# A change to a kernel

A Trainium2 kernel in raw Bass. Each change is traced through the code before it is run; then its result is given, and at the end why.

## The inputs

From the reference program:

~~~python
D_MODEL = 2048
BATCH = 1
SEQ = 256
DEPTH = 1
MIX_WIDTH = D_MODEL
ATT_HEADS = 8
ATT_HEAD_DIM = (MIX_WIDTH // 2) // ATT_HEADS
ATT_WIDTH = ATT_HEADS * ATT_HEAD_DIM
DILATED_CONFIGS = ((128, 1), (512, 4), (2048, 16))
RET_HEADS = 8
RET_V_DIM = (MIX_WIDTH - ATT_WIDTH) // RET_HEADS
RET_K_DIM = RET_V_DIM // 2
RET_QK_WIDTH = RET_HEADS * RET_K_DIM
RET_WIDTH = RET_HEADS * RET_V_DIM
RET_CHUNK = 128
IN_WIDTHS = (ATT_WIDTH, ATT_WIDTH, ATT_WIDTH, RET_QK_WIDTH, RET_QK_WIDTH, RET_WIDTH, RET_WIDTH)
IN_WIDTH = sum(IN_WIDTHS)
IN_SPLITS = tuple(int(i) for i in np.cumsum(IN_WIDTHS)[:-1])
D_FF = ((8 * D_MODEL // 3 + 255) // 256) * 256
N_ADA = 9
EPS = 1e-6
kernel_name = 'hybrid_dilated_attn_retention_macaron_adaln'
_drawn_inputs = setup_inputs
def setup_inputs(seed: int = 0) -> dict:
    key = jax.random.key(seed)
    ks = jax.random.split(key, 16)
    D = D_MODEL
    f32 = jnp.float32
    def nrm(k, shape, scale):
        return jax.random.normal(k, shape, f32) * scale
    def gain(k):
        return 1.0 + 0.01 * jax.random.normal(k, (DEPTH, D), f32)
    return {
        'x': jax.random.normal(ks[0], (BATCH, SEQ, D), f32),
        'c': jax.random.normal(ks[1], (BATCH, D), f32),
        'w_ada': nrm(ks[2], (DEPTH, D, N_ADA * D), 0.5 * D ** -0.5),
        'b_ada': nrm(ks[3], (DEPTH, N_ADA * D), 0.01),
        'g_ffn1': gain(ks[4]),
        'w1_gate': nrm(ks[5], (DEPTH, D, D_FF), D ** -0.5),
        'w1_up': nrm(ks[6], (DEPTH, D, D_FF), D ** -0.5),
        'w1_down': nrm(ks[7], (DEPTH, D_FF, D), D_FF ** -0.5),
        'g_mix': gain(ks[8]),
        'w_in': nrm(ks[9], (DEPTH, D, IN_WIDTH), D ** -0.5),
        'w_out': nrm(ks[10], (DEPTH, MIX_WIDTH, D), MIX_WIDTH ** -0.5),
        'g_ffn2': gain(ks[11]),
        'w2_gate': nrm(ks[12], (DEPTH, D, D_FF), D ** -0.5),
        'w2_up': nrm(ks[13], (DEPTH, D, D_FF), D ** -0.5),
        'w2_down': nrm(ks[14], (DEPTH, D_FF, D), D_FF ** -0.5),
        'g_final': 1.0 + 0.01 * jax.random.normal(ks[15], (D,), f32),
    }
def setup_inputs(seed=0):
    import zlib
    import numpy as np
    out = dict(_drawn_inputs(seed))
    spreads = {}
    factors = {'b_ada': 5.944, 'g_ffn1': 8.0, 'g_mix': 8.0, 'g_ffn2': 8.0, 'g_final': 5.49}
    for name, (base, spread) in spreads.items():
        noise = np.random.default_rng([zlib.crc32(name.encode()), seed]).standard_normal(out[name].shape)
        drawn = base * np.exp(spread * noise) if base else spread * noise
        out[name] = __import__('jax').numpy.asarray(drawn.astype(out[name].dtype))
    for name, factor in factors.items():
        out[name] = (out[name] * factor).astype(out[name].dtype)
    return out
~~~

## The kernel

This version passes the check below. Parts that the changes do not touch are left out, as marked.

~~~python
from contextlib import ExitStack
import numpy as np
import concourse.bass as bass
import concourse.mybir as mybir
F32 = mybir.dt.float32
F32R = mybir.dt.float32r
BF16 = mybir.dt.bfloat16
ALU = mybir.AluOpType
ACT = mybir.ActivationFunctionType
AX = mybir.AxisListType
P = 128
T = 256
D = 2048
DT = D // P
FF = 5632
GW = 512
NT = GW // P
KC = 2
CH = KC * GW
RING = 4
HEADS = 8
# ... lines 22 to 26 left out
NEG = -1.0e30
BODIES = FF // GW
FA = 6
# ... lines 30 to 62 stand in the diff
                at += 2 * SLICES
            tiles = (bodies - (0 if bodies == FA else FA)) * NT
            for q in range(4):
                add(DOWN, q % 2, tiles // KC, at, column=q)
                at += tiles // KC
        if f == 0:
# ... lines 69 to 73 left out
            for q in range(4):
                add(OUT, q % 2, SLICES, at, column=q)
                at += SLICES
            marks["ffn2"] = at
# ... lines 78 to 86 stand in the diff
QUARTERS = ((0, 0), (0, 1), (1, 0), (1, 1), (0, 2), (1, 2), (0, 3), (1, 3))
UNITS = ((0, 0, 2), (0, 2, 2), (0, 4, 4), (1, 0, 2), (1, 2, 2), (1, 4, 4), (0, 8, 4), (1, 8, 4), (0, 12, 4), (1, 12, 4))
NU = len(UNITS)
FREED = {q: max(i for i, (t, k, _) in enumerate(UNITS) if QUARTERS.index((t, k // 4)) == q - 4) + 1 for q in range(4, 8)}
HEADS_FROM = MARKS["in"] + 35
ROT_AT = (MARKS["in"] + 57, MARKS["in"] + 65)
# ... lines 93 to 99 stand in the diff
    for (c0, n0), (c1, n1) in zip(ADA_PACE, ADA_PACE[1:]):
        at += [c0 + (c1 - c0) * (i + 1) // (n1 - n0) - 1 for i in range(n1 - n0)]
# ... lines 102 to 107 stand in the diff
    table = {}
    def put(chunk, *stages):
        table.setdefault(chunk, []).extend(stages)
# ... lines 111 to 130 left out
    for layer, v in enumerate(GATES):
        put(vector_done(v) + 1, ("gate_col", layer))
    for n in (1, 2):
        put(NORM_AT[n] - 4, ("mod_scale", n))
    res = 0
# ... lines 136 to 147 stand in the diff
            put(e, ("in_keep", g.n))
        else:
            n = next((n for n, c in NORM_AT.items() if c - 4 * g.count < e <= c), None)
            if e not in NORM_AT.values():
                put(e, ("residual", res))
                if n is not None:
                    put(e, ("squares", 4 * n + g.column))
                    if n == 3:
                        put(e + 2, ("final_gain", g.column))
                    if g.column == 2:
                        put(e + 2, ("partial", n))
# ... lines 159 to 164 stand in the diff
        put(h0 + 3 * h + 1, ("scores", h), ("mask", h))
        put(h0 + 3 * h + 2, ("exp", h))
        put(h0 + 3 * h + 3, ("probs", h))
# ... lines 168 to 193 left out
def ring():
    extra = {NORM_AT[n] + 1 + i: RING + i for n in (1, 2) for i in range(2)}
    slot, before, user, turn = [], [], {}, 0
    for c in range(CHUNKS):
        if c in extra:
            at = extra[c]
        else:
            at, turn = turn % RING, turn + 1
        slot.append(at)
        before.append(user.get(at))
        user[at] = c
# ... lines 205 to 225 stand in the diff
                pending = i // 4 - 1
                order.append(("scale", pending))
    return order
# ... lines 229 to 233 left out
def tables():
# ... lines 235 to 237 left out
    at = np.arange(T, dtype=np.float32).reshape(2, P).T[:, :, None]
# ... lines 239 to 242 left out
    count = sum(((dist >= 0) & (dist <= window) & (dist % dilation == 0)).astype(float)
# ... lines 244 to 250 left out
def build(nc, x_in, c_in, w_ada, b_ada, gains_in, g_final, w_all, table_in_hbm, out_t):
    with ExitStack() as ctx:
        def sb(name, shape, dt=F32):
            return ctx.enter_context(nc.sbuf_tensor(name, shape, dt))
        def sem(name):
            return ctx.enter_context(nc.semaphore(name))
# ... lines 257 to 259 left out
        low = (nc.sbuf_base + 31) // 32 * 32
        sb("stationary", [P, HID_BYTES // 4])
        xsp = sb("x_split", [P, DT, 2 * T], F32R)
        whi = sb("w_hi", [P, RING, CH], F32R)
        wlo = sb("w_lo", [P, RING, CH], F32R)
        xs = sb("residual", [P, 2, D])
# ... lines 266 to 271 left out
        ada = sb("ada", [P, 9 * DT])
        gain = sb("gains", [P, 3, DT])
        scl = sb("mod_scale", [P, DT])
# ... lines 275 to 277 left out
        gate_col = sb("gate_col", [P, DT])
# ... lines 279 to 282 left out
        root = sb("root", [P, 2])
# ... lines 284 to 293 left out
        araw = nc.alloc_sbuf_tensor_at("ada_raw", [P, LATE, D], F32, offset=late_at)
        whx = nc.alloc_sbuf_tensor_at("w_hi_ahead", [P, 2, CH], F32R, offset=late_at)
        wlx = nc.alloc_sbuf_tensor_at("w_lo_ahead", [P, 2, CH], F32R, offset=late_at + 2 * CH * 4)
        hid = nc.alloc_sbuf_tensor_at("hidden", [P, FA * NT, 2 * T], F32R, offset=low)
        proj = nc.alloc_sbuf_tensor_at("projections", [P, MIX_IN // P, T], F32, offset=low)
# ... lines 299 to 304 stand in the diff
            tb[name] = tab[:, at:at + n]
            at += n
        ident, eps, cos, sin = tb["ident"], tb["eps"], tb["cos"], tb["sin"]
        mask, count = tb["mask"], tb["count"]
        junk = s0[:, :].bitcast(BF16)
        c_in_sem = sem("c_in")
        ident_in = sem("ident_in")
        const_in = sem("const_in")
# ... lines 313 to 319 stand in the diff
        raw_in = [sem(f"raw_in{i}") for i in range(RING)]
        early_in = [sem(f"early_in{i}") for i in range(EARLY)]
        ada_in = [sem(f"ada_in{i}") for i in range(LATE)]
# ... lines 323 to 325 left out
        w_free = sem("w_free")
        ada_step = sem("ada_step")
# ... lines 328 to 330 left out
        silu_ready = sem("silu_ready")
        hid_f32 = sem("hid_f32")
        hid_turned = sem("hid_turned")
        hid_hi = sem("hid_hi")
        hid_ready = sem("hid_ready")
# ... lines 336 to 342 left out
        mod_hi = sem("mod_hi")
# ... lines 344 to 348 left out
        xt_kept = sem("xt_kept")
        mod_f32 = sem("mod_f32")
# ... lines 351 to 378 left out
        def hid_tiles(b):
            n = b % BODIES
            first = NT * (n if n < FA else n - FA)
            return slice(first, first + NT)
        def hid_buf(b):
# ... lines 384 to 401 stand in the diff
            return (s1, s2)[q % 2]
        def w_parts(c):
            at = SLOT[c]
# ... lines 405 to 411 left out
        def turned(u):
            t, k, count = UNITS[u]
            return ps[:, 4 + QUARTERS.index((t, k // 4)) % 4, k % 4 * P:(k % 4 + count) * P]
        def plain_unit(u):
            t, k, count = UNITS[u]
# ... lines 417 to 423 left out
        def plain(j):
            return s3[:, 512 * (j % 2):512 * (j % 2) + 512]
# ... lines 426 to 432 left out
        def turned_pair(n):
            first, second = (AQ + n, AK + n) if n < HEADS else (RQ + n - HEADS, RK + n - HEADS)
# ... lines 435 to 440 left out
        def _(sp):
            def w_chunk(c):
                if c >= RING:
                    sp.wait_ge(lo_ready, c - RING + 1)
                sp.dma_start(raw[:, c % RING, :], w_all[c]).then_inc(raw_in[c % RING], 16)
            def early_tile(i):
                if i >= EARLY:
                    sp.wait_ge(ada_step, i - EARLY + 1)
                sp.dma_start(ada_early[:, i % EARLY, :], w_ada[i]).then_inc(early_in[i % EARLY], 16)
# ... lines 450 to 463 stand in the diff
            sp.dma_start(c_col[:, :], c_in).then_inc(c_in_sem, 16)
            sp.dma_start(tab[:, 0:EARLY_COLS], table_in_hbm[:, 0:EARLY_COLS]).then_inc(ident_in, 16)
# ... lines 466 to 482 stand in the diff
                at = ADA_AT[i] + 8
                for n in (1, 2):
                    if ADA_AT[i] < NORM_AT[n] < ADA_AT[i + LATE]:
                        at = NORM_AT[n] + 12
                late.setdefault(at, []).append(ADA_EARLY + i + LATE)
            stores = {vector_done(v) + 8: layer for layer, v in enumerate(GATES)}
            loads = {max(vector_done(v) + 11, (0, MARKS["in"] + 8, MARKS["ffn2"] + 8)[layer]): layer
# ... lines 490 to 496 stand in the diff
                        sp.wait_ge(w_free, c - 12 + 3)
                    late_tile(i)
                if c in stores:
                    gate_store(stores[c])
# ... lines 501 to 507 stand in the diff
                    sp.dma_start(c_row[:, :], g_final.to_broadcast([P, D])).then_inc(final_in, 16)
            half = 2 * GW
            for t in range(2):
                sp.wait_ge(out_act, t + 1)
                sp.dma_start(out_t[:, t, 0:half], xs[:, t, 0:half]).then_inc(out_stored, 16)
                sp.wait_ge(out_dve, t + 1)
                sp.dma_start(out_t[:, t, half:], xs[:, t, half:]).then_inc(out_stored, 16)
            sp.wait_ge(out_stored, 64)
        @block.scalar
        def _(act):
            def w_hi(c):
                act.wait_ge(raw_in[c % RING], 16 * (c // RING + 1))
                if BEFORE[c] is not None:
                    act.wait_ge(w_free, BEFORE[c] + 1)
                if SLOT[c] >= RING:
# ... lines 523 to 543 stand in the diff
                for t in range(2):
                    ins = nc.scalar.copy(proj[:, g.tile0:g.tile0 + NT, t * P:t * P + P],
                                         ps[:, 2 * g.side + t, :].rearrange("p (n i) -> p n i", i=P))
                ins.then_inc(in_kept, 1)
            def squares(m):
# ... lines 549 to 562 left out
            def take_root(m):
# ... lines 564 to 566 left out
                nc.scalar.activation(root[:, t:t + 1], ssq[:, t, 3:4], ACT.Sqrt, bias=part[:, t:t + 1],
                                     scale=1.0 / D).then_inc(root_ready, 1)
# ... lines 569 to 574 left out
            def keep_x(j):
                act.wait_ge(xt_done, j + 1)
                nc.scalar.copy(xnt[:, 2 * j:2 * j + 2, :], by_tile(j, 2)).then_inc(xt_kept, 1)
            def modulate_first(j):
                act.wait_ge(const_in, 32)
                act.wait_ge(scl_ready, j + 1)
                act.wait_ge(xt_kept, j + 1)
                if j >= 2:
                    act.wait_ge(mod_ready, j - 1)
                for t, k in enumerate((2 * j, 2 * j + 1)):
# ... lines 585 to 590 stand in the diff
                n, u = m
                t, k0, tiles = UNITS[u]
                act.wait_ge(scl_ready, SLICES + n)
                act.wait_ge(xt_done, unit_count((n, max(i for i, (half, k, _) in enumerate(UNITS) if (half, k // 4) == (t, k0 // 4)))))
                act.wait_ge(mod_ready, last_before(n, u))
                for i in range(tiles):
                    k = k0 + i
                    ins = nc.scalar.activation(plain_unit(u)[:, i * P:i * P + P], turned(u)[:, i * P:i * P + P], ACT.Identity,
                                               scale=scl[:, k:k + 1], bias=ada[:, 3 * n * DT + k:3 * n * DT + k + 1])
                ins.then_inc(mod_f32, 1)
            def final(t):
                act.wait_ge(rinv_ready, 6 + t)
                act.wait_ge(gained, 2)
                nc.scalar.activation(xs[:, t, 0:2 * GW], xs[:, t, 0:2 * GW], ACT.Copy, scale=rinv[:, t:t + 1]).then_inc(out_act, 1)
            def keep_qk(n):
                act.wait_ge(qk_turned, n + 1)
                nc.scalar.copy(turned_pair(n), ps[:, 7, :].rearrange("p (n t) -> p n t", t=T)).then_inc(qk_kept, 1)
# ... lines 608 to 612 left out
            def keep_p(h):
# ... lines 614 to 616 left out
                nc.scalar.copy(att_buf(s1, h), ps[:, 5, 0:3 * P]).then_inc(pt_kept, 1)
            def att_hi(h):
                act.wait_ge(ao_done, h + 1)
                nc.scalar.copy(y_split(h)[0], ps[:, 6, 0:T]).then_inc(y_hi, 1)
            def keep_o(h):
                act.wait_ge(ro_done, h + 1)
                nc.scalar.copy(proj[:, RV + h, :], ps[:, 5, 0:T]).then_inc(ro_kept, 1)
# ... lines 624 to 627 left out
            def silu_g(half):
                act.wait_ge(in_kept, len(IN_GROUPS) - 1 + half)
                g = proj[:, RG + 4 * half:RG + 4 * half + 4, :]
                nc.scalar.activation(g, g, ACT.Silu).then_inc(g_silu, 1)
# ... lines 632 to 638 stand in the diff
            nc.scalar.activation(c_col[:, :], c_col[:, :], ACT.Silu).then_inc(c_col_ready, 1)
            act.wait_ge(ident_in, 16)
            warm_root(0)
            act.wait_ge(c_turned, 1)
            nc.scalar.copy(c_row[:, 0:D // 2], ps[:, 4:6, :].rearrange("p b n -> p (b n)")).then_inc(c_ready, 1)
            for t in range(2):
                act.wait_ge(x_in_sem[t], 16)
# ... lines 646 to 648 left out
            nc.scalar.activation(root[:, :], ssq[:, :, 0], ACT.Sqrt, bias=eps[:, 0:1], scale=1.0 / D).then_inc(root_ready, 1)
            act.wait_ge(rinv_ready, 1)
            normed_first(0)
            normed_first(1)
            keep_x(0)
# ... lines 654 to 682 stand in the diff
                    if name in stage:
                        stage[name](n)
        @block.vector
        def _(dve):
            steps = [0]
            def then(ins):
                steps[0] += 1
                ins.then_inc(dve_step, 1)
                dve.wait_ge(dve_step, steps[0])
            def w_lo(c):
                dve.wait_ge(hi_ready, c + 1)
                hi, lo = w_parts(c)
                nc.vector.tensor_tensor(lo, raw[:, c % RING, :], hi.bitcast(F32), ALU.subtract).then_inc(lo_ready, 1)
            def ada_tile(i):
                if i < ADA_EARLY:
                    dve.wait_ge(early_in[i % EARLY], 16 * (i // EARLY + 1))
# ... lines 699 to 705 stand in the diff
                nc.vector.tensor_tensor_reduce(junk, src, c_row[:, :], 1.0, ada[:, m:m + 1], ALU.mult, ALU.add,
                                               ada[:, m:m + 1]).then_inc(ada_step, 1)
            def set_gate(layer):
                v = GATES[layer]
                dve.wait_ge(ada_step, max(i for i, m in enumerate(ADA_ORDER) if m // DT == v) + 1)
                if layer > 0:
                    dve.wait_ge(gate_out, 16 * layer)
                nc.vector.tensor_scalar(gate_col[:, :], ada[:, v * DT:v * DT + DT], (0.5, 1.0, 0.5)[layer], None,
                                        ALU.mult).then_inc(gate_ready, 1)
            def mod_scale(n, tiles=slice(0, DT), done=None):
                v = 3 * n + 1
# ... lines 717 to 740 stand in the diff
                cols = slice(GW * g.column, GW * g.column + GW)
                dve.wait_ge(w_free, g.last + 1)
                dve.wait_ge(gate_in, 16 * (1 if r < 8 else 2 if r < 12 else 3))
                if r > 0:
                    dve.wait_ge(res_step, 2 * r)
                for t in range(2):
                    ins = nc.vector.tensor_tensor(s1[:, t * GW:t * GW + GW], ps[:, 2 * g.side + t, :], gate_row[:, cols],
# ... lines 748 to 750 left out
                for t in range(2):
                    nc.vector.tensor_tensor(xs[:, t, cols], xs[:, t, cols], s1[:, t * GW:t * GW + GW],
                                            ALU.add).then_inc(res_step, 1)
            def tail_residual(m):
# ... lines 755 to 759 left out
                else:
                    dve.wait_ge(w_free, g.last + 1)
                dve.wait_ge(res_step, 2 * r + t)
                part_sum = s1[:, t * GW:t * GW + GW]
                ins = nc.vector.tensor_tensor(part_sum, ps[:, 2 * g.side + t, :], gate_row[:, cols], ALU.mult)
# ... lines 765 to 770 left out
            def partial(n):
                dve.wait_ge(sq_ready, 5 * n)
                then(nc.vector.tensor_reduce(total[:, :], ssq[:, :, 0:3], AX.X, ALU.add))
                nc.vector.tensor_scalar(part[:, :], total[:, :], 1.0 / D, EPS, ALU.mult, ALU.add).then_inc(part_ready, 1)
            def inverse(m):
# ... lines 776 to 780 left out
            def final_gain(q):
# ... lines 782 to 784 left out
                for t in range(2):
                    ins = nc.vector.tensor_tensor(xs[:, t, cols], xs[:, t, cols], c_row[:, cols], ALU.mult)
                ins.then_inc(gained, 1)
            def final(t):
# ... lines 789 to 794 left out
                nc.vector.tensor_scalar(x, x, rinv[:, t:t + 1], None, ALU.mult).then_inc(out_dve, 1)
            def normed(m):
                n, (t, q) = m[0], QUARTERS[m[1]]
                if q >= 2:
                    last = max(u for u, (half, k, _) in enumerate(UNITS) if half == t and k // 4 == q - 2)
                    dve.wait_ge(xt_done, unit_count((n, last)))
# ... lines 801 to 808 stand in the diff
                t, k, tiles = UNITS[m[1]]
                y = plain_unit(m[1]).rearrange("p (n t) -> p n t", t=P)
                hi = xsp[:, k:k + tiles, t * P:t * P + P]
                lo = xsp[:, k:k + tiles, T + t * P:T + t * P + P]
                dve.wait_ge(mod_f32, unit_count(m))
                then(nc.vector.tensor_copy(hi, y))
                nc.vector.tensor_tensor(lo, y, hi.bitcast(F32), ALU.subtract).then_inc(mod_ready, 1)
            def mask_scores(h):
# ... lines 817 to 819 left out
                else:
                    dve.wait_ge(ada_step, ada_done(HEADS_FROM + 1))
                e = att_buf(s0, h)
                nc.vector.scalar_tensor_tensor(out=e, in0=ps[:, 4, 0:3 * P], scalar=ATT_SCALE, in1=mask,
                                               op0=ALU.mult, op1=ALU.add).then_inc(sc_masked, 1)
# ... lines 825 to 827 left out
                nc.vector.tensor_scalar(nmx[:, h % 2, :], mx[:, h % 2, :], -1.0, None, ALU.mult).then_inc(max_ready, 1)
# ... lines 829 to 857 left out
            def decayed(h):
# ... lines 859 to 863 left out
                nc.vector.tensor_tensor(a[:, T:T + P], ps[:, 4, T:T + P], dec[:, 0:P], ALU.mult).then_inc(ra_kept, 1)
# ... lines 865 to 880 left out
            def gated(h):
                dve.wait_ge(g_silu, h // 4 + 1)
                g = proj[:, RG + h, :]
                nc.vector.tensor_tensor(g, proj[:, RV + h, :], g, ALU.mult).then_inc(y_ret, 1)
            def ret_lo(p):
# ... lines 886 to 892 stand in the diff
                     "std": inverse_var, "norm_o": norm_o, "gated": gated, "split_ret": ret_lo}
            dve.wait_ge(c_turned, 2)
            nc.vector.tensor_copy(c_row[:, D // 2:], ps[:, 6:8, :].rearrange("p b n -> p (b n)")).then_inc(c_ready, 1)
            dve.wait_ge(c_ready, 2)
            dve.wait_ge(const_in, 32)
            for kind, n in OPENING:
                if kind == "ada":
                    ada_tile(n)
                elif kind == "inverse":
                    dve.wait_ge(root_ready, 1)
                    nc.vector.reciprocal(rinv[:, :], root[:, :]).then_inc(rinv_ready, 1)
                elif kind == "w":
                    w_lo(n)
                elif kind == "scale":
# ... lines 907 to 913 stand in the diff
                if c + RING < CHUNKS:
                    w_lo(c + RING)
        @block.tensor
        def _(pe):
            def product_chunk(c, x, k0, bank, first, last, tokens=(0, 1)):
                whole, rest = w_parts(c)
                for k in range(k0, k0 + KC):
                    at = (k - k0) * GW
                    hi, lo = whole[:, at:at + GW], rest[:, at:at + GW]
                    for t in tokens:
                        x_hi, x_lo = x(k, t)
                        o = ps[:, bank + t, :]
                        nc.tensor.matmul(o, x_hi, hi, start=(first and k == k0), stop=False, skip_group_check=True)
                        nc.tensor.matmul(o, x_hi, lo, start=False, stop=False, skip_group_check=True)
                        ins = nc.tensor.matmul(o, x_lo, hi, start=False, stop=(last and k == k0 + KC - 1), skip_group_check=True)
                if 1 in tokens:
                    ins.then_inc(w_free, 1)
                return ins
# ... lines 932 to 936 left out
            def banks_free(g):
                if g.kind == GATE:
                    pe.wait_ge(silu_ready, g.n + 1)
                elif g.kind == UP:
                    pe.wait_ge(hid_f32, g.n + 1)
                elif g.kind == IN:
                    pe.wait_ge(in_kept, g.n + 1)
                else:
                    pe.wait_ge(res_free, RES_GROUPS.index(g) + 1)
# ... lines 946 to 957 stand in the diff
                ins.then_inc(hid_turned, 1)
            def turn_x(j):
                pe.wait_ge(xn_ready, j // 2 + 1)
                x = scaled(j // 2)
                for k in (2 * j, 2 * j + 1):
                    for t in range(2):
                        ins = nc.tensor.transpose(ps[:, j, k % 2 * T + t * P:k % 2 * T + t * P + P],
                                                  x[:, t * GW + k % 4 * P:t * GW + k % 4 * P + P], ident)
                ins.then_inc(xt_done, 1)
            def turn_unit(n, u):
                t, k, tiles = UNITS[u]
                quarter = QUARTERS.index((t, k // 4))
                pe.wait_ge(xn_ready, xn_count(n, t, k // 4))
                if quarter >= 4:
                    pe.wait_ge(mod_f32, SLICES + NU * (n - 1) + FREED[quarter])
# ... lines 973 to 977 left out
            def turn_qk(n):
                if n < HEADS:
                    pe.wait_ge(in_kept, AK // NT + n // NT + 1)
# ... lines 981 to 984 left out
                pair = turned_pair(n)
# ... lines 986 to 1015 left out
            def ret_scores(h):
# ... lines 1017 to 1024 left out
                nc.tensor.matmul(ps[:, 4, T:T + P], k[:, P:T], q[:, P:T], start=True, stop=True).then_inc(ra_done, 1)
            def ret_out(h):
                pe.wait_ge(ra_kept, h + 1)
                pe.wait_ge(in_kept, RV // NT + h // NT + 1)
# ... lines 1029 to 1035 left out
                nc.tensor.matmul(ps[:, 5, P:T], a[:, T:T + P], v[:, P:T], start=False, stop=True).then_inc(ro_done, 1)
            def turn_y(p):
# ... lines 1038 to 1044 left out
                for i in range(2):
                    for t in range(2):
                        ins = nc.tensor.transpose(by_tile(y_bank(p), 2)[:, i, t * P:t * P + P],
                                                  proj[:, RG + 2 * p + i, t * P:t * P + P], ident)
                ins.then_inc(y_turned, 1)
# ... lines 1050 to 1056 stand in the diff
                        before = RES_GROUPS.index(g) // 4
                        done = (0, FA, None, BODIES, BODIES + FA)[before]
                        pe.wait_ge(hid_ready, done + i // 2 + 1)
                    return halves(hid)
                elif g.kind == OUT:
                    if g.column == 0:
                        pe.wait_ge(y_ready, 2 * i + 2 if i < 4 else HEADS + i - 3)
# ... lines 1064 to 1079 stand in the diff
            def tail(g, n):
                for t in range(2):
                    for i in range(g.count - TAIL, g.count):
                        if t == 0:
                            pe.wait_ge(lo_ready, g.chunks[i] + 1)
# ... lines 1085 to 1091 left out
            def head(g, n):
                banks_free(g.ahead)
                for t in range(2):
                    for i in range(TAIL):
                        if t == 0:
                            pe.wait_ge(lo_ready, g.first + i + 1)
# ... lines 1098 to 1102 left out
                        if (t, 2 * i) in [unit[:2] for unit in UNITS]:
                            pe.wait_ge(mod_ready, unit_count((n, [unit[:2] for unit in UNITS].index((t, 2 * i)))))
# ... lines 1105 to 1107 left out
            pe.wait_ge(ident_in, 16)
            pe.wait_ge(c_col_ready, 1)
            for k in range(DT):
# ... lines 1111 to 1125 stand in the diff
                    start = TAIL
# ... lines 1127 to 1133 stand in the diff
                    tail(g, norm + 1)
RES_AT = {1: 4, 2: 8, 3: 16}
TAIL_NUMBER = {7: 1, 11: 2, 19: 3}
def chunks(w):
# ... lines 1138 to 1141 left out
def weights_in_order(w1_gate, w1_up, w1_down, w_in, w_out, w2_gate, w2_up, w2_down):
# ... lines 1143 to 1146 left out
    for g in GROUPS:
        if g.kind in (GATE, UP):
            part = ffn[g.n // BODIES][0 if g.kind == GATE else 1][g.n % BODIES]
        elif g.kind == DOWN:
            first = downs // 4 % 2 * (FA * NT // KC)
# ... lines 1152 to 1157 left out
def ada_in_order(w):
    w = w.T.reshape(9, D, D)
    tiles = [w[v].reshape(P, DT, D).transpose(1, 0, 2) if v in GATES else w[v].reshape(DT, P, D) for v in range(9)]
# ... lines 1161 to 1187 left out
~~~

## The check

Each version is built for the chip and then run in the instruction-level simulator with its race detector on. The run must end, and the outputs must be finite and agree with the reference within bounds. A version can fail by a data race, a semaphore race, a deadlock, NaN or inf, wrong values, a read of memory that it has not written, or a refusal by the build. The simulator fills memory that was never written with NaN and refuses most reads of bytes that still belong to an earlier tile.

## Change 1, to the kernel above

~~~diff
--- before.py
+++ after.py
@@ -30,33 +30,40 @@
 EARLY = 4
 LATE = 2
 SLICES = DT // KC
-FIRST = 4
-PART = 4
+SET = 4
 GATES = (2, 5, 8)
 AQ, AK, AV, RQ, RK, RV, RG = 0, 8, 16, 24, 28, 32, 40
 class Group:
-    def __init__(self, kind, n, side, chunks, ahead=None, tile0=0, column=0):
+    def __init__(self, kind, n, side, chunks, ahead=None, tile0=0, column=0, parted=0, early_side=None):
         self.kind, self.n, self.side, self.chunks, self.count = kind, n, side, list(chunks), len(chunks)
         self.first, self.last = self.chunks[0], self.chunks[-1]
         self.ahead, self.tile0, self.column = ahead, tile0, column
+        self.parted, self.early_side = parted, early_side
 GATE, UP, DOWN, IN, OUT = "gate", "up", "down", "in", "out"
+EARLY_STEPS = ([(8, 0), (9, 0), (10, 0), (11, 0), (4, 0), (5, 0), (10, 1), (11, 1), (6, 0), (7, 0)]
+               + [(g, s) for s in (1, 2) for g in range(4, 8)])
+STEPS = EARLY_STEPS + [(g, s) for s in range(SLICES) for g in range(SET)]
 def plan():
-    groups, held, at = [], {}, 0
+    groups, held = [], {}
     numbers = {GATE: 0, UP: 0, DOWN: 0, IN: 0, OUT: 0}
-    def add(kind, side, count, first, tile0=0, column=0, chunks=None):
-        g = Group(kind, numbers[kind], side, chunks or range(first, first + count), held.get(side), tile0, column)
+    def add(kind, side, count, first, tile0=0, column=0, early=(), early_side=None):
+        g = Group(kind, numbers[kind], side, [*early, *range(first, first + count)], held.get(side), tile0, column,
+                  len(early), early_side)
         numbers[kind] += 1
         held[side] = g
         groups.append(g)
-    start, middle = FIRST * PART, FIRST * (PART + SLICES)
-    for i in range(FIRST):
-        add((GATE, UP)[i % 2], i, 0, 0, chunks=range(start + i, middle, FIRST))
-    at = 2 * FIRST * SLICES
-    for i in range(FIRST):
-        add((GATE, UP)[i % 2], i, 0, 0, chunks=[*range(i, start, FIRST), *range(middle + i, at, FIRST)])
+    at = len(STEPS)
+    for i in range(3 * SET):
+        early = [c for c, (g, _) in enumerate(STEPS) if g == i]
+        if i < SET:
+            add((GATE, UP)[i % 2], i, 0, 0, early=early)
+            groups[-1].parted = 0
+        else:
+            add((GATE, UP)[i % 2], i % 2, SLICES - len(early), at, early=early, early_side=i % SET)
+            at += SLICES - len(early)
     marks = {}
     for f in range(2):
-        for first, bodies in ((FIRST if f == 0 else 0, FA), (FA, BODIES)):
+        for first, bodies in ((FA if f == 0 else 0, FA), (FA, BODIES)):
             for b in range(first, bodies):
                 add(GATE, 0, SLICES, at)
                 add(UP, 1, SLICES, at + SLICES)
@@ -78,9 +85,10 @@
     marks["end"] = at
     return groups, marks
 GROUPS, MARKS = plan()
-WHOLE, PARTED, LATER = GROUPS[:FIRST], GROUPS[FIRST:2 * FIRST], GROUPS[2 * FIRST:]
-OPEN_END = 2 * FIRST * SLICES
-ADA_FROM = FIRST * (PART + SLICES) - RING
+WHOLE, PARTED, LATER = GROUPS[:SET], GROUPS[SET:3 * SET], GROUPS[SET:]
+ASIDE = sorted(PARTED, key=lambda g: g.chunks[g.parted - 1])
+OPEN_END = len(STEPS)
+OPEN_W = OPEN_END - 2
 CHUNKS = MARKS["end"]
 NORM_AT = {1: MARKS["in"] - 1, 2: MARKS["ffn2"] - 1, 3: CHUNKS - 1}
 TAIL = 4
@@ -93,7 +101,7 @@
 RET_FROM = MARKS["in"] + 71
 ADA_ORDER = ([16 * v + k for s in range(SLICES) for v in (1, 0) for k in (2 * s, 2 * s + 1)]
              + [16 * v + k for v in (2, 4, 3, 5, 7, 6, 8) for k in range(DT)])
-ADA_PACE = ((ADA_FROM, 0), (MARKS["in"] - 8, 82), (MARKS["in"] + 6, 82), (MARKS["in"] + 33, 91),
+ADA_PACE = ((OPEN_W, 0), (MARKS["in"] - 8, 82), (MARKS["in"] + 6, 82), (MARKS["in"] + 33, 91),
             (MARKS["out"], 91), (MARKS["out"] + 20, 96), (MARKS["ffn2"] + 10, 96), (MARKS["ffn2"] + 78, 112))
 def ada_chunks():
     at = []
@@ -102,6 +110,8 @@
     return at
 ADA_AT = ada_chunks()
 ADA_EARLY = SLICES * 4
+LOW_UNTIL = PARTED[5].last - 8
+ADA_LOW = sum(at <= LOW_UNTIL for at in ADA_AT)
 def vector_done(v):
     return ADA_AT[max(i for i, m in enumerate(ADA_ORDER) if m // DT == v) - ADA_EARLY]
 def schedule():
@@ -136,12 +146,10 @@
     for g in GROUPS:
         e = g.last
         if g.kind == GATE:
-            if g in PARTED:
-                put(e, ("gate_sum", g.n))
             put(e, ("silu", g.n))
         elif g.kind == UP:
             put(e, ("product", g.n))
-            turn = e + 2 if g.n >= FIRST else OPEN_END + 2 + 2 * g.n
+            turn = e + 2 if g not in WHOLE else OPEN_END + 2 * g.n
             put(turn, ("turn_hid", g.n))
             put(turn + 1, ("hid_lo", g.n))
         elif g.kind == IN:
@@ -159,6 +167,8 @@
             else:
                 boundary(n, res)
             res += 1
+    for i, g in enumerate(PARTED):
+        put(g.ahead.last + (0 if g.kind == GATE else 2), ("restore", i))
     h0 = HEADS_FROM
     for h in range(HEADS):
         put(h0 + 3 * h, ("turn_qk", h))
@@ -205,21 +215,16 @@
     return slot, before
 SLOT, BEFORE = ring()
 def opening():
-    order = [("ada", 0), ("ada", 1), ("inverse", 0), ("ada", 2), ("ada", 3), ("scale", 0), ("w", 0), ("low", 0)]
-    order += [("w", 1), ("ada", 4), ("w", 2), ("ada", 5), ("w", 3), ("ada", 6), ("w", 4), ("w", 5), ("ada", 7), ("scale", 1),
-              ("w", 6), ("low", 1), ("w", 7)]
-    for s in range(2, PART):
-        i = 4 * s
-        order += [("ada", i), ("ada", i + 1), ("ada", i + 2), ("w", i), ("w", i + 1), ("ada", i + 3), ("scale", s),
-                  ("w", i + 2), ("low", s), ("w", i + 3)]
-    i, start, end = 4 * PART, FIRST * PART, ADA_FROM
-    pending = None
-    for c in range(start, end):
+    order = [("ada", 0), ("ada", 1), ("ada", 2), ("inverse", 0), ("ada", 3), ("scale", 0), ("w", 0), ("low", 0)]
+    order += [("w", 1), ("ada", 4), ("w", 2), ("ada", 5), ("w", 3), ("ada", 6), ("w", 4), ("ada", 7), ("scale", 1)]
+    i, pending = 8, 1
+    first, last = 5, OPEN_W - 4
+    for c in range(first, OPEN_W):
         order.append(("w", c))
         if pending is not None:
             order.append(("low", pending))
             pending = None
-        if i < 4 * SLICES and (c - start) * 16 // 26 >= i - 4 * PART:
+        while i < ADA_EARLY and (c - first) * (ADA_EARLY - 8) >= (i - 7) * (last - first):
             order.append(("ada", i))
             i += 1
             if i % 4 == 0:
@@ -299,6 +304,7 @@
         proj_r = nc.alloc_sbuf_tensor_at("projections_split", [P, MIX_IN // P, T], F32R, offset=low)
         ada_early = nc.alloc_sbuf_tensor_at("ada_early", [P, EARLY, D], F32, offset=low)
         xnt = nc.alloc_sbuf_tensor_at("x_turned", [P, DT, T], F32, offset=low + EARLY * D * 4)
+        ada_low = nc.alloc_sbuf_tensor_at("ada_raw_low", [P, LATE, D], F32, offset=low + EARLY * D * 4)
         ps = ctx.enter_context(nc.psum_tensor("banks", [P, 8, 512], F32))
         tb, at = {}, 0
         for name, n in TABLE:
@@ -313,7 +319,7 @@
         c_col_ready = sem("c_col_ready")
         c_turned = sem("c_turned")
         set_aside = sem("set_aside")
-        gate_summed = sem("gate_summed")
+        restored = sem("restored")
         table_in = sem("table_in")
         final_in = sem("final_in")
         x_in_sem = [sem(f"x_in{t}") for t in range(2)]
@@ -384,18 +390,15 @@
             return (s1, s2)[b % 2]
         def by_tile(bank, n):
             return ps[:, bank:bank + (n + 1) // 2, :].rearrange("p b (n t) -> p (b n) t", t=T)
-        def hid_bank(b):
-            return 6 if b in (1, 3) else 4
-        def aside(g):
-            at = (g.n - PARTED[0].n) * 2 * GW
-            if g.kind == GATE:
+        def aside(i):
+            at = i % 2 * 2 * GW
+            if i < 4:
+                return araw[:, i // 2, at:at + 2 * GW]
+            if i < 6:
                 return gate_row[:, at:at + 2 * GW]
             return tab[:, EARLY_COLS + at:EARLY_COLS + at + 2 * GW]
         def group(kind, n):
             return next(g for g in GROUPS if g.kind == kind and g.n == n)
-        def hid_source(b):
-            g = group(GATE, b)
-            return aside(g) if g in PARTED else hid_buf(b)[:, :]
         def both(buf):
             return buf.rearrange("p (b n) -> p b n", b=2)
         def scaled(q):
@@ -450,14 +453,21 @@
             def late_tile(i):
                 if i - ADA_EARLY >= LATE:
                     sp.wait_ge(ada_step, i - LATE + 1)
-                sp.dma_start(araw[:, i % LATE, :], w_ada[i]).then_inc(ada_in[i % LATE], 16)
+                else:
+                    sp.wait_ge(mod_f32, SLICES)
+                if i < ADA_EARLY + ADA_LOW:
+                    place = ada_low
+                else:
+                    sp.wait_ge(restored, 4)
+                    place = araw
+                sp.dma_start(place[:, i % LATE, :], w_ada[i]).then_inc(ada_in[i % LATE], 16)
             def gate_store(layer):
                 sp.wait_ge(gate_ready, layer + 1)
                 sp.dma_start(gate_hbm[layer].rearrange("(p j) -> p j", j=DT), gate_col[:, :]).then_inc(gate_out, 16)
             def gate_load(layer):
                 sp.wait_ge(gate_out, 16 * layer + 16)
                 if layer == 0:
-                    sp.wait_ge(hid_turned, FIRST)
+                    sp.wait_ge(restored, 6)
                 else:
                     sp.wait_ge(res_free, (8, 12)[layer - 1])
                 sp.dma_start(gate_row[:, :], gate_hbm[layer:layer + 1].to_broadcast([P, D])).then_inc(gate_in, 16)
@@ -466,17 +476,15 @@
             early_tile(0)
             sp.dma_start(ada[:, :], b_ada).then_inc(const_in, 16)
             sp.dma_start(gain[:, :, :], gains_in).then_inc(const_in, 16)
-            sp.dma_start(xs[:, 0, :], x_in[:, 0, :]).then_inc(x_in_sem[0], 16)
             early_tile(1)
-            sp.dma_start(xs[:, 1, :], x_in[:, 1, :]).then_inc(x_in_sem[1], 16)
-            for i in range(2, EARLY):
-                early_tile(i)
-            for c in range(RING):
-                w_chunk(c)
+            early_tile(2)
+            for t in range(2):
+                sp.dma_start(xs[:, t, :], x_in[:, t, :]).then_inc(x_in_sem[t], 16)
+            early_tile(3)
             for kind, n in OPENING:
                 if kind == "ada" and n >= EARLY:
                     early_tile(n)
-                elif kind == "w" and n >= RING:
+                elif kind == "w":
                     w_chunk(n)
             late = {}
             for i in range(len(ADA_AT) - LATE):
@@ -490,7 +498,7 @@
                      for layer, v in enumerate(GATES)}
             for i in range(LATE):
                 late_tile(ADA_EARLY + i)
-            for c in range(ADA_FROM, CHUNKS):
+            for c in range(OPEN_W, CHUNKS):
                 w_chunk(c)
                 for i in late.get(c, ()):
                     if c - 12 in (NORM_AT[1], NORM_AT[2]):
@@ -501,7 +509,7 @@
                 if c in loads:
                     gate_load(loads[c])
                 if c == OPEN_END + 16:
-                    sp.wait_ge(hid_f32, FIRST)
+                    sp.wait_ge(restored, 8)
                     sp.dma_start(tab[:, EARLY_COLS:], table_in_hbm[:, EARLY_COLS:]).then_inc(table_in, 16)
                 if c == CHUNKS - 60:
                     sp.wait_ge(ada_step, 9 * DT)
@@ -523,21 +531,29 @@
                     act.wait_ge(ada_step, ada_done(c))
                 nc.scalar.copy(w_parts(c)[0], raw[:, c % RING, :]).then_inc(hi_ready, 1)
             def set_group_aside(g):
-                act.wait_ge(w_free, g.chunks[PART - 1] + 1)
-                nc.scalar.copy(both(aside(g)), ps[:, 2 * g.side:2 * g.side + 2, :]).then_inc(set_aside, 1)
+                act.wait_ge(w_free, g.chunks[g.parted - 1] + 1)
+                nc.scalar.copy(both(aside(PARTED.index(g))), ps[:, 2 * g.early_side:2 * g.early_side + 2, :]).then_inc(set_aside, 1)
+            def restore(i):
+                g = PARTED[i]
+                act.wait_ge(set_aside, len(PARTED))
+                if g.kind == GATE:
+                    act.wait_ge(silu_ready, g.ahead.n + 1)
+                else:
+                    act.wait_ge(hid_f32, g.ahead.n + 1)
+                nc.scalar.copy(ps[:, 2 * g.side:2 * g.side + 2, :], both(aside(i))).then_inc(restored, 1)
             def silu(b):
                 g = group(GATE, b)
-                if g in PARTED:
-                    act.wait_ge(gate_summed, b - PARTED[0].n + 1)
-                    nc.scalar.activation(aside(g), aside(g), ACT.Silu).then_inc(silu_ready, 1)
-                    return
                 act.wait_ge(w_free, g.last + 1)
-                if b >= FIRST:
+                if b >= 2:
                     act.wait_ge(hid_turned, b - 1)
                 nc.scalar.activation(both(hid_buf(b)[:, :]), ps[:, 2 * g.side:2 * g.side + 2, :], ACT.Silu).then_inc(silu_ready, 1)
             def hid_high(b):
                 act.wait_ge(hid_turned, b + 1)
-                nc.scalar.copy(hid[:, hid_tiles(b), 0:T], by_tile(hid_bank(b), NT)).then_inc(hid_hi, 1)
+                if b == 0:
+                    act.wait_ge(ada_step, ADA_EARLY)
+                elif b == 4:
+                    act.wait_ge(ada_step, ADA_EARLY + ADA_LOW)
+                nc.scalar.copy(hid[:, hid_tiles(b), 0:T], by_tile(4, NT)).then_inc(hid_hi, 1)
             def in_keep(i):
                 g = IN_GROUPS[i]
                 act.wait_ge(w_free, g.last + 1)
@@ -585,6 +601,8 @@
                     ins = nc.scalar.activation(plain(j)[:, t * T:t * T + T], xnt[:, k, :], ACT.Identity, scale=scl[:, k:k + 1],
                                                bias=ada[:, k:k + 1])
                 ins.then_inc(mod_f32, 1)
+                if j < 2:
+                    return
                 act.wait_ge(mod_f32, j + 1)
                 nc.scalar.copy(xsp[:, 2 * j:2 * j + 2, 0:T], plain(j).rearrange("p (n t) -> p n t", t=T)).then_inc(mod_hi, 1)
             def modulate(m):
@@ -632,7 +650,7 @@
             def ret_hi(p):
                 act.wait_ge(y_turned, p + 1)
                 nc.scalar.copy(y_pair(p)[0], by_tile(y_bank(p), 2)).then_inc(y_hi, 1)
-            stage = {"silu": silu, "turn_hid": hid_high, "in_keep": in_keep, "squares": squares, "root": take_root,
+            stage = {"silu": silu, "restore": restore, "turn_hid": hid_high, "in_keep": in_keep, "squares": squares, "root": take_root,
                      "tail_squares": tail_squares, "warm_root": warm_root, "final": final, "mod": modulate, "turn_qk": keep_qk, "exp": exp, "turn_p": keep_p, "split_att": att_hi,
                      "ret_out": keep_o, "std": std, "silu_g": silu_g, "split_ret": ret_hi}
             act.wait_ge(c_in_sem, 16)
@@ -654,29 +672,30 @@
             keep_x(1)
             w_hi(0)
             modulate_first(0)
+            w_hi(1)
             normed_first(2)
             keep_x(2)
             keep_x(3)
-            w_hi(1)
+            w_hi(2)
             normed_first(3)
             keep_x(4)
             keep_x(5)
-            w_hi(2)
+            w_hi(3)
             keep_x(6)
             keep_x(7)
-            w_hi(3)
             pending = None
             for kind, n in OPENING:
                 if kind == "scale" and n > 0:
                     pending = n
-                elif kind == "w" and n >= FIRST:
+                elif kind == "w" and n >= RING:
+                    for g in ASIDE:
+                        if g.chunks[g.parted - 1] == n - RING:
+                            set_group_aside(g)
                     w_hi(n)
                     if pending is not None:
                         modulate_first(pending)
                         pending = None
-                    if FIRST * PART <= n < FIRST * PART + FIRST:
-                        set_group_aside(PARTED[n - FIRST * PART])
-            for c in range(ADA_FROM - RING, CHUNKS):
+            for c in range(OPEN_W - RING, CHUNKS):
                 if c + RING < CHUNKS:
                     w_hi(c + RING)
                 for name, n in SCHEDULE.get(c, ()):
@@ -699,7 +718,7 @@
                     src = ada_early[:, i % EARLY, :]
                 else:
                     dve.wait_ge(ada_in[i % LATE], 16 * ((i - ADA_EARLY) // LATE + 1))
-                    src = araw[:, i % LATE, :]
+                    src = (ada_low if i < ADA_EARLY + ADA_LOW else araw)[:, i % LATE, :]
                 m = ADA_ORDER[i]
                 if i > 0:
                     dve.wait_ge(ada_step, i)
@@ -717,24 +736,15 @@
                 dve.wait_ge(ada_step, max(i for i, m in enumerate(ADA_ORDER) if m // DT in (v, v - 1)) + 1 if n else done)
                 nc.vector.scalar_tensor_tensor(out=scl[:, tiles], in0=ada[:, v * DT + tiles.start:v * DT + tiles.stop], scalar=1.0,
                                                in1=gain[:, n, tiles], op0=ALU.add, op1=ALU.mult).then_inc(scl_ready, 1)
-            def gate_sum(b):
-                g = group(GATE, b)
+            def product(b):
+                g, gate = group(UP, b), hid_buf(b)[:, :]
                 dve.wait_ge(w_free, g.last + 1)
-                nc.vector.tensor_tensor(both(aside(g)), ps[:, 2 * g.side:2 * g.side + 2, :], both(aside(g)),
-                                        ALU.add).then_inc(gate_summed, 1)
-            def product(b):
-                g, gate = group(UP, b), hid_source(b)
-                dve.wait_ge(w_free, g.last + 1)
-                up = ps[:, 2 * g.side:2 * g.side + 2, :]
-                if g in PARTED:
-                    then(nc.vector.tensor_tensor(both(aside(g)), up, both(aside(g)), ALU.add))
-                    up = both(aside(g))
                 dve.wait_ge(silu_ready, b + 1)
-                nc.vector.tensor_tensor(both(gate), both(gate), up, ALU.mult).then_inc(hid_f32, 1)
+                nc.vector.tensor_tensor(both(gate), both(gate), ps[:, 2 * g.side:2 * g.side + 2, :], ALU.mult).then_inc(hid_f32, 1)
             def hid_low(b):
                 dve.wait_ge(hid_hi, b + 1)
                 tiles = hid_tiles(b)
-                nc.vector.tensor_tensor(hid[:, tiles, T:2 * T], by_tile(hid_bank(b), NT), hid[:, tiles, 0:T].bitcast(F32),
+                nc.vector.tensor_tensor(hid[:, tiles, T:2 * T], by_tile(4, NT), hid[:, tiles, 0:T].bitcast(F32),
                                         ALU.subtract).then_inc(hid_ready, 1)
             def residual(r):
                 g = RES_GROUPS[r]
@@ -801,8 +811,12 @@
                 nc.vector.tensor_scalar(xn_buf(t, q), xs[:, t, GW * q:GW * q + GW], rinv[:, t:t + 1], None,
                                         ALU.mult).then_inc(xn_ready, 1)
             def low_first(j):
-                dve.wait_ge(mod_hi, j + 1)
                 pair = xsp[:, 2 * j:2 * j + 2, :]
+                if j < 2:
+                    dve.wait_ge(mod_f32, j + 1)
+                    then(nc.vector.tensor_copy(pair[:, :, 0:T], plain(j).rearrange("p (n t) -> p n t", t=T)))
+                else:
+                    dve.wait_ge(mod_hi, j - 1)
                 nc.vector.tensor_tensor(pair[:, :, T:2 * T], plain(j).rearrange("p (n t) -> p n t", t=T),
                                         pair[:, :, 0:T].bitcast(F32), ALU.subtract).then_inc(mod_ready, 1)
             def split_x(m):
@@ -886,7 +900,7 @@
                 dve.wait_ge(y_hi, HEADS + p + 1)
                 hi, lo = y_pair(p)
                 nc.vector.tensor_tensor(lo, by_tile(y_bank(p), 2), hi.bitcast(F32), ALU.subtract).then_inc(y_ready, 1)
-            stage = {"ada": ada_tile, "gate_col": set_gate, "mod_scale": mod_scale, "gate_sum": gate_sum, "product": product, "hid_lo": hid_low,
+            stage = {"ada": ada_tile, "gate_col": set_gate, "mod_scale": mod_scale, "product": product, "hid_lo": hid_low,
                      "residual": residual, "tail_residual": tail_residual, "partial": partial, "inverse": inverse,
                      "final_gain": final_gain, "final": final, "xn": normed, "split_x": split_x, "mask": mask_scores,
                      "probs": probs, "split_att": att_lo, "rotate": rotated, "ret_scores": decayed, "stats": head_stats,
@@ -907,7 +921,7 @@
                     mod_scale(0, slice(2 * n, 2 * n + 2), 4 * n + 4)
                 else:
                     low_first(n)
-            for c in range(ADA_FROM - RING, CHUNKS):
+            for c in range(OPEN_W - RING, CHUNKS):
                 for name, n in SCHEDULE.get(c, ()):
                     if name in stage:
                         stage[name](n)
@@ -946,12 +960,10 @@
             def turn_hid(b):
                 pe.wait_ge(hid_f32, b + 1)
                 if b == 0:
-                    pe.wait_ge(gate_summed, 2)
-                elif b == 1:
-                    pe.wait_ge(hid_f32, FIRST)
-                else:
-                    pe.wait_ge(hid_ready, b - 1 if b < FIRST else b)
-                h, turned = hid_source(b), by_tile(hid_bank(b), NT)
+                    pe.wait_ge(silu_ready, 2)
+                else:
+                    pe.wait_ge(hid_ready, b)
+                h, turned = hid_buf(b), by_tile(4, NT)
                 for n in range(NT):
                     for t in range(2):
                         ins = nc.tensor.transpose(turned[:, n, t * P:t * P + P], h[:, t * GW + n * P:t * GW + n * P + P], ident)
@@ -1050,7 +1062,7 @@
             stage = {"turn_hid": turn_hid, "turn_qk": turn_qk, "scores": scores, "turn_p": turn_p,
                      "attend": attend, "ret_scores": ret_scores, "ret_out": ret_out, "turn_y": turn_y}
             def operand(g, i):
-                if g.kind in (GATE, UP) and g.n < FIRST:
+                if g in WHOLE or g in PARTED:
                     pe.wait_ge(mod_ready, i + 1)
                 elif g.kind == DOWN:
                     if g.column == 0 and i % 2 == 0:
@@ -1064,16 +1076,19 @@
                     return mixed
                 return halves(xsp)
             def chunk(g, i):
-                c = g.chunks[i]
-                begins = i == 0 or g in PARTED and i == PART
-                if g in WHOLE and begins:
-                    pe.wait_ge(set_aside, g.side + 1)
-                elif g in PARTED and i == 0:
-                    pe.wait_ge(xt_kept, 2 * g.side + 2)
+                c, side, begins = g.chunks[i], g.side, i == 0
+                if i < g.parted:
+                    side = g.early_side
+                if g in PARTED and i == g.parted:
+                    pe.wait_ge(restored, PARTED.index(g) + 1)
+                elif begins and c < SET:
+                    pe.wait_ge(xt_kept, 2 * side + 2)
+                elif begins and c < OPEN_END:
+                    pe.wait_ge(set_aside, max(n for n, a in enumerate(ASIDE) if a.early_side == side and a.chunks[a.parted - 1] < c) + 1)
                 elif begins:
                     banks_free(g.ahead)
                 pe.wait_ge(lo_ready, c + 1)
-                product_chunk(c, operand(g, i), KC * i, 2 * g.side, begins, i == g.count - 1)
+                product_chunk(c, operand(g, i), KC * i, 2 * side, begins, i == g.count - 1)
                 for name, n in SCHEDULE.get(c, ()):
                     if name in stage:
                         stage[name](n)
@@ -1111,15 +1126,16 @@
                 ins = nc.tensor.transpose(ps[:, 4 + k // 4, k % 4 * P:k % 4 * P + P], c_col[:, k:k + 1].to_broadcast([P, P]), ident)
                 if k % 8 == 7:
                     ins.then_inc(c_turned, 1)
-            for j in range(8):
+            for j in range(4):
                 turn_x(j)
-            for groups, slices in ((PARTED, range(PART)), (WHOLE, range(SLICES)), (PARTED, range(PART, SLICES))):
-                for i in slices:
-                    for g in groups:
-                        chunk(g, i)
+            for c, (g, i) in enumerate(STEPS):
+                chunk(GROUPS[g], i)
+                if c < 2:
+                    turn_x(4 + 2 * c)
+                    turn_x(5 + 2 * c)
             norm = 0
             for g in LATER:
-                start, end = 0, g.count
+                start, end = g.parted, g.count
                 if g.first - 1 in (NORM_AT[1], NORM_AT[2]):
                     norm += 1
                     head(g, norm)
@@ -1127,7 +1143,7 @@
                 if g.last in NORM_AT.values():
                     end -= TAIL
                 for i in range(start, end):
-                    if start and i % 2 == 0:
+                    if start == TAIL and i % 2 == 0:
                         pe.wait_ge(mod_ready, unit_count((norm, 7 if i == TAIL else NU - 1)))
                     chunk(g, i)
                 if end < g.count:
~~~

### Trace

1. Hunks in order.
- Plan: 12 gate/up groups, `parted`/`early_side`, `STEPS`; OPEN_END, OPEN_W, `ASIDE` and the ada pace change.
- `ADA_LOW` and schedule: `restore` stages are added, `gate_sum` is removed.
- `opening()`: new interleave.
- `ada_low`: a new name over `xnt`'s bytes. Semaphore `restored` replaces `gate_summed`. `aside(i)` now covers araw, gate_row and tab.
- SP: `late_tile` waits, `gate_load(0)` waits on restored 6, load order changes, and the table load waits on restored 8.
- ACT: `set_group_aside`, `restore`, `silu`, `hid_high`, and `modulate_first` returns early for j<2.
- DVE: `product` is simplified and `low_first` copies the high half itself for j<2.
- PE: `turn_hid` always uses banks 4 and 5, `chunk` picks sides, `turn_x` is split around chunks 0 and 1.

2. Numbers of the plan. SLICES = 16/2 = 8. EARLY_STEPS has 10+8 = 18 entries and STEPS adds 8*4 = 32, so OPEN_END = 50 and OPEN_W = 48. Early chunks: g8 {0}, g9 {1}, g10 {2,6}, g11 {3,7}, g4 {4,10,14}, g5 {5,11,15}, g6 {8,12,16}, g7 {9,13,17}. WHOLE g0..g3 take 18..49, with last chunks 46, 47, 48, 49. The rest run g4 50-54, g5 55-59, g6 60-64, g7 65-69, g8 70-76, g9 77-83, g10 84-89, g11 90-95. The total is 96 = 12*8, so the weight count agrees.

3. Does an early group start in a bank still in use? `ASIDE` order is g8, g9, g10, g11, g4, g5, g6, g7. Chunk 4 (side 0) waits set_aside 1, chunk 5 waits 2, chunk 8 waits 3, chunk 9 waits 4, chunks 18..21 wait 5..8. ACT saves g10 at n=10 on w_free 7, after w_hi(9), which needs chunk 5 freed and chunk 9 loaded. PE can reach that. Chunks 0..3 wait xt_kept 2, 4, 6, 8; banks 4..7 are turned after chunks 0 and 1, and ACT's `keep_x(4)` follows `normed_first(2)`. No cycle there.

4. Does the restored partial sum accumulate? `begins = i == 0`, so chunk 50 (g4, i=3) has start=False. The PSUM page of the Trainium skill says a matmul without first_mm adds onto engine-written data where the bit is set, and g0's matmuls set every column of banks 0 and 1. For g8 the bits remain from g0 through g4 and g6. Side 1 is alike through g1. That closes on "if BEGIN is only i == 0".

5. The first split. `low_first(0)` waits mod_f32 1 and copies under `then`. For j=2 it waits mod_hi 1, which is ACT's first mod_hi increment, since j=0,1 return early. Ada 31 falls at c=44: (44-5)*24 = 936 >= 24*39 = 936. Scale 7 follows, and low 7 comes after w 45, before PE's slice 7 at chunk 46. Closed.

6. Is `ada_low` safe over `xnt`? Both are 16384 bytes at low+32768. The first two late tiles wait mod_f32 8, which is `modulate_first(7)`, the last reader of xnt. ADA_AT[i] = 48 + 208(i+1)//82 - 1 with MARKS["in"] = 264. LOW_UNTIL = 83-8 = 75 gives ADA_LOW = 11. Hidden body 4 starts at low+32768 and waits ada_step 43. Body 0 waits ada_step 32. Covered.

7. The restores. Schedule places are `g.ahead.last` plus 0 or 2: restore 0 at 46, 1 at 49, 2 at 54, 3 at 61, 4 at 64, 5 at 71, 6 at 76 (g10, ahead g8), 7 at 85 (g11, ahead g9, 83+2). Restore 0 needs silu_ready 1, emitted at 46 earlier in the list. Restore 1 needs hid_f32 1 from product(0) at 47. Chunk 50 waits restored 1, chunk 55 waits 2, chunk 60 waits 3, chunk 65 waits 4. ACT's positions precede these, as w_hi(c+4) needs chunk c freed and chunk c+4 loaded.

8. `turn_hid(0)` after chunk 50 writes banks 4 and 5, which held g2. It waits silu_ready 2, g2's only reader. Body 1 after chunk 52 waits hid_ready 1, from `hid_low(0)` at 51. Ordered.

9. SP's waits in the main loop. The first araw tile (local 11) is issued at ADA_AT[9]+8 = 72+8 = 80 and waits restored 4, a stage at 61. By then w_chunk(80) has waited lo_ready 77, so that wait resolves.

10. The table load: `if c == OPEN_END + 16: sp.wait_ge(restored, 8)`. With OPEN_END = 50 this is c = 66. SP has issued w_chunk(66) and stops before w_chunk(67). Can restored reach 8 with only chunks 0..66 loaded? ACT's loop at c runs `w_hi(c + RING)` first, and w_hi waits `raw_in[c % RING]`. At c = 62 it does w_hi(66). At c = 63 it calls w_hi(67), which waits raw_in[3] for 16*17; only SP's w_chunk(67) supplies it. Restores done by c = 62 are 0..3, so restored = 4. Restore 7 sits at c = 85, behind w_hi(67)..w_hi(89).

11. Could another engine free SP? Only `restore` on ACT increments `restored`, and ACT handles its stages in program order. DVE stops in w_lo(67) on hi_ready 68, and PE stops at chunk 67 on lo_ready 68. The old line waited hid_f32 4 at c = 80, which rested on earlier stages; the new one asks for a stage 19 chunks ahead of the load position, against a ring of 4 raw slots. The cycle is SP (restored 8) → ACT (raw_in for chunk 67) → SP.

12. Remaining places. `gate_load(0)` waits restored 6 (stage 71), and its place is at least vector_done(2)+11. Tiles of vector 2 are the first 16 after ada 31, so vector_done(2) = 48+208*16//82-1 = 87 and the load is at 98: reachable, had SP got there. The neighbours of the `late_at` region stand in left-out lines; the verdict does not need them.

13. Weighing: steps 3 to 9 show ordered accesses up to chunk 66. Step 10 is a cycle present on every schedule and met before any output is stored. The forecast is a hang with SP waiting on restored 8 at value 4.

Verdict before the run: it deadlocks (chance of passing: 3 in 100).

### Result

The version deadlocked.

~~~text
DeadlockException: Deadlock detected!
simulate(): machine quiescent with 6 timeline(s) still parked — deadlock:
  Core 0: SP waits for ACT, ACT waits for SP.
  Core 0: SP is stuck at I-270 (DMACopy, kernel.py:513): restored (Sem106) is 4 and must be >= 8. ACT I-2142 (TensorCopy, kernel.py:543) would add 1, but comes 7 instructions after I-2132, where ACT is stuck; 3 more instructions would add to it.
  Core 0: ACT is stuck at I-2132 (EventSemaphore, just before kernel.py:532): raw_in3 (Sem114) is 256 and must be >= 272. SP I-272 (DMACopy, kernel.py:448) would add 16, but comes 1 instruction after I-270, where SP is stuck; 147 more instructions would add to it.
  Core 0: PL is stuck at I-16324 (EventSemaphore): barrier_Pool_Activation_PE_DVE_SP_gather (Sem96) is 0 and must be >= 4. ACT I-16315 (Drain, just after kernel.py:622) would add 1, but comes 1478 instructions after I-2132, where ACT is stuck; 3 more instructions would add to it.
  Core 0: DVE is stuck at I-4677 (TensorTensor, kernel.py:714): hi_ready (Sem122) is 67 and must be >= 68. ACT I-2133 (TensorCopy, kernel.py:532) would add 1, but comes 1 instruction after I-2132, where ACT is stuck; 588 more instructions would add to it.
  Core 0: PE is stuck at I-7945 (EventSemaphore, just before kernel.py:940): lo_ready (Sem123) is 67 and must be >= 68. DVE I-4677 (TensorTensor, kernel.py:714) would add 1, but DVE is stuck at it; 588 more instructions would add to it.
~~~

## Trying a fix

Steps 10 and 11 found this fault. SP is stuck with `restored` at 4 of 8, behind it `w_chunk(67)`; ACT is stuck on `raw_in3` at 256 of 272, which that chunk supplies. The table load must move to or past chunk 89, four chunks after restore 7's stage at 85.

~~~diff
--- before.py
+++ after.py
@@ -509,5 +509,5 @@
                 if c in loads:
                     gate_load(loads[c])
-                if c == OPEN_END + 16:
+                if c == PARTED[-1].last:
                     sp.wait_ge(restored, 8)
                     sp.dma_start(tab[:, EARLY_COLS:], table_in_hbm[:, EARLY_COLS:]).then_inc(table_in, 16)
~~~

The load now follows `w_chunk(95)`, which waits for `lo_ready` 92. That count needs ACT's `w_hi(91)` at place 87, after restore 7 at 85, so the wait for eight restores cannot close a cycle. The waits at 80 for four restores and at 98 for six also resolve. The table is still early for the heads. The risk is a second fault past chunk 66, such as a likely clash over the `late_at` bytes; no printed line shows one. Chance of passing: 85 in 100.

The patched version passed the check.

The patched version passed, so the wait for eight restores ends and no second fault shows; it was not run on a chip. The patch cures the fault. It gives up an early table load: place 95 against 66, six past the lowest workable 89. "must move" holds only while the load stays in SP's queue and the tiles and restores keep their places. The `late_at` clash the forecast called likely rested on left-out lines and did not appear. No other place needs mending.

## Why change 1 failed

A queue blocks on its wait, so an increment whose engine first needs a load issued later in that queue never comes. The rule follows from the code and the message.

The same condition line was safe before the change. `OPEN_END` was 64, so the load stood at 80, and it waited for `hid_f32` 4, met by a product stage at chunk 63.

A chip would hang too (not run): the Trainium skill's page on debugging hangs names unsatisfiable semaphore waits as a cause.

The trace in hindsight. The verdict before the run was right: a hang with SP waiting for `restored` 8 at value 4. Steps 10 and 11 decided it, and both hold.

Recounted and agreeing with the code: group chunks up to 95, restore places 46 to 85, `ADA_LOW` = 11, the first `araw` tile at 80, `gate_load(0)` at 98.

The patched version passes with only the table load moved, so the simulator met no failure in the accesses that steps 3 to 9 weigh. Step 12 left the neighbours of `late_at` open because those lines are left out; the verdict did not rest on them.

To carry over. When a wait on a load queue is changed to a count produced by later stages, or the chunk constant that places it moves, compute the chunk of the last increment and check that its engine can reach it using only the loads already issued ahead of the wait.
